# A change to a kernel

A Trainium2 kernel in Tile. Each change is traced through the code before it is run; then its result is given, and at the end why.

## The inputs

From the reference program:

~~~python
D_MODEL = 1024
BATCH = 1
SEQ = 256
DEPTH = 2
N_MEM = 256
HEAD_DIM = 64
N_MEM_HEADS = 4
MEM_WIDTH = N_MEM_HEADS * HEAD_DIM
CONV_WIDTH = D_MODEL - MEM_WIDTH
CONV_K = 3
N_Q_HEADS = CONV_WIDTH // HEAD_DIM
N_KV_HEADS = 4
GROUP = N_Q_HEADS // N_KV_HEADS
Q_WIDTH = N_Q_HEADS * HEAD_DIM
KV_WIDTH = N_KV_HEADS * HEAD_DIM
A_PROJ = 3 * CONV_WIDTH + MEM_WIDTH
B_PROJ = Q_WIDTH + MEM_WIDTH
WINDOW = 128
BLOCK = 128
REL_BUCKETS = 32
REL_MAX_DIST = 128
D_FF = ((8 * D_MODEL + 3 * 256 - 1) // (3 * 256)) * 256
N_A = DEPTH // 2
N_B = DEPTH - N_A
EPS = 1e-5
N_MIXERS = 2
N_ML_LAYERS = (DEPTH + 1) // 2
N_NSA_LAYERS = DEPTH // 2
RMS_EPS = 1e-6
LN_EPS = 1e-6
NEG_INF = -1e30
ML_INNER = 2 * D_MODEL
ML_HEADS = 4
ML_DH = ML_INNER // ML_HEADS
ML_CONV = 4
ML_QKV_BLK = 4
ML_NBLK = ML_INNER // ML_QKV_BLK
ML_CHUNK = 64
NSA_HEADS = 16
NSA_GROUPS = 4
NSA_HPG = NSA_HEADS // NSA_GROUPS
NSA_DK = 64
NSA_DV = 64
NSA_INNER = NSA_HEADS * NSA_DV
ROPE_DIM = NSA_DK // 4
def setup_inputs(seed=0):
    out = dict(first_inputs(seed))
    for name, value in second_inputs(seed + 1).items():
        if name != "x":
            out[name + "_2"] = value
    return out
def setup_inputs(seed=0):
    import zlib
    import numpy as np
    out = dict(_drawn_inputs(seed))
    spreads = {}
    factors = {'kv_norm': 3.934,
     'b_sinks': 6.75,
     'mem_norm': 7.967,
     'ml_conv_b_2': 3.077,
     'ml_ln_w_2': 5.395,
     'ml_skip_2': 8.0,
     'nsa_norm_2': 8.0,
     'nsa_b_gate_2': 8.0,
     'nsa_cmp_pe_2': 4.659,
     'final_norm_2': 2.957}
    for name, (base, spread) in spreads.items():
        noise = np.random.default_rng([zlib.crc32(name.encode()), seed]).standard_normal(out[name].shape)
        drawn = base * np.exp(spread * noise) if base else spread * noise
        out[name] = __import__('jax').numpy.asarray(drawn.astype(out[name].dtype))
    for name, factor in factors.items():
        out[name] = (out[name] * factor).astype(out[name].dtype)
    return out
~~~

## The kernel

This version passes the check below. Parts that the changes do not touch are left out, as marked.

~~~python
from contextlib import ExitStack
import numpy as np
import concourse.bass as bass
import concourse.tile as tile
from concourse import mybir
from concourse.masks import make_identity
from concourse._compat import with_exitstack
F32 = mybir.dt.float32
F32R = mybir.dt.float32r
I32 = mybir.dt.int32
AF = mybir.ActivationFunctionType
OP = mybir.AluOpType
AX = mybir.AxisListType
P = 128
S = 256
D = 1024
NEG = -1.0e30
WARM = 10
RSQ_B = -(0.5 ** (1.0 / 3))
RSQ_A = -((-0.375 * RSQ_B) ** 0.2)
RSQ_GUESS = int(0x5F3759DF + (np.log2(-RSQ_A) - 0.01) * 2 ** 23) - 2 ** 31
def _blocks(name, layer, cols):
    return [(name, layer, np.asarray(cols[i:i + P])) for i in range(0, len(cols), P)]
def _phase_a(blocks):
    out = [("grp", blocks[:4], i) for i in range(4)]
    out += [("blk", b, 0) for b in blocks[4:]]
    return out
def _phase_b(name, layer, nk, rows=None):
    rows = np.arange(nk * P) if rows is None else rows
    out = []
    for h in range(2):
        for i in range(nk // 2):
            out.append(("row", (name, layer, rows[i * 256:(i + 1) * 256],
                                np.arange(512 * h, 512 * h + 512)), i))
    return out
ML_Z_AFTER = ()
OUT_ORDER = [6, 7, 0, 1, 2, 3, 4, 5]
def _phase_k(name, order):
    return [("rowk", (name, 0, k), 0) for k in order]
def _a_in_blocks():
# ... lines 41 to 45 left out
    for i in range(2):
        out.append(q[i]); kinds.append(("q", i))
    out += [c[0], u[0], b[0]]; kinds += [("c", 0), ("u", 0), ("b", 0)]
    for i in range(1, 6):
# ... lines 50 to 52 left out
def _ffn_blocks(layer):
    g = _blocks("w_gate", layer, np.arange(2816))
    u = _blocks("w_up", layer, np.arange(2816))
    out, kinds = [], []
    for i in range(22):
        out += [g[i], u[i]]
        kinds += [("g", i), ("u", i)]
    return out, kinds
def _swa_blocks():
    k = _blocks("w_kv", None, np.arange(256))
    q = _blocks("b_w_q", 0, np.arange(768))
    m = _blocks("b_w_q", 0, np.arange(768, 1024))
    first = m + q[0:2], [("m", 0), ("m", 1), ("q", 0), ("q", 1)]
    return first, (k, [("k", 0), ("k", 1)]), (q[2:], [("q", i) for i in range(2, 6)])
def _ml_blocks():
    x = _blocks("ml_w_in_2", 0, np.arange(2048))
    z = _blocks("ml_w_in_2", 0, np.arange(2048, 4096))
    out, kinds = [], []
    nz = 0
    for i in range(16):
        out.append(x[i]); kinds.append(("x", i))
        if i in ML_Z_AFTER:
            out.append(z[nz]); kinds.append(("z", nz))
            nz += 1
    return out + z[nz:], kinds + [("z", i) for i in range(nz, 16)]
def _nsa_gate_cols():
    h, b = np.meshgrid(np.arange(16), np.arange(3), indexing="xy")
    return (3584 + 3 * h + b).reshape(-1)
def _nsa_blocks():
    def f(a, n):
        return _blocks("nsa_w_in_2", 0, np.arange(a, a + n))
    q, kc, vc = f(0, 1024), f(1024, 256), f(1280, 256)
    ks, kw, z = f(1536, 256), f(2048, 256), f(2560, 1024)
    gate = [("nsa_w_in_2", 0, _nsa_gate_cols())]
    first = kc + vc + ks + kw + gate
    k1 = [(n, i) for n in ("kc", "vc", "ks", "kw") for i in range(2)] + [("g", 0)]
    rest, k2 = [], []
    for i in range(8):
        rest += [q[i], z[i]]
        k2 += [("q", i), ("z", i)]
    return (first, k1), (rest, k2)
def stream():
    out = []
    mk = [("w_mem_kv", l, np.arange(128 * b, 128 * b + 128)) for l in range(2) for b in range(2)]
    out += [("grp", mk, i) for i in range(4)]
    out += [("row2", "w_mem_kv", i) for i in range(4)]
    out += _phase_a(_a_in_blocks()[0])
    out += _phase_b("a_w_out", 0, 8)
    out += _phase_a(_ffn_blocks(0)[0]) + _phase_b("w_down", 0, 22)
    first, kk, rest = _swa_blocks()
    out += _phase_a(first[0])
    out += [("blk", b, 0) for b in kk[0]]
    out += [("row", ("w_kv", None, np.arange(i * 256, i * 256 + 256), np.arange(256, 512)), i)
            for i in range(4)]
    out += [("blk", b, 0) for b in rest[0]]
    out += _phase_k("b_w_out", OUT_ORDER)
    out += _phase_a(_ffn_blocks(1)[0]) + _phase_b("w_down", 1, 22)
    out += _phase_a(_ml_blocks()[0])
    out += _phase_k("ml_w_out_2", range(16))
    first, rest = _nsa_blocks()
    out += _phase_a(first[0])
    vcols = np.concatenate([np.arange(1792, 2048), np.arange(2304, 2560)])
    out += [("row", ("nsa_w_in_2", 0, np.arange(i * 256, i * 256 + 256), vcols), i) for i in range(4)]
    out += [("blk", b, 0) for b in rest[0]]
    out += _phase_k("nsa_w_out_2", range(8))
    return out
# ... lines 119 to 121 left out
    def mat(name, layer):
        a = inputs[name]
        return a if layer is None else a[layer]
# ... lines 125 to 148 left out
_SM = {}
# ... lines 150 to 156 left out
NSM = _n
NGAIN = 72
def lay_small(inputs):
    sm = np.zeros((P, NSM), np.float32)
    def put(name, a):
        o, w = _SM[name]
        a = a.reshape(a.shape[0], -1)
        sm[:a.shape[0], o:o + w] = a
    def feat(v):
        return v.reshape(-1, P).T
# ... lines 167 to 193 left out
def lay_band(rel_bias):
    qi = np.arange(P)[:, None]
    kj = np.arange(2 * P)[None, :]
    dist = qi + P - kj
    ok = (dist >= 0) & (dist < 128)
    dd = np.clip(dist, 1, 127).astype(np.float32)
    large = 16 + (np.log(dd / np.float32(16)) / np.float32(np.log(8.0)) * np.float32(16)).astype(np.int32)
    bucket = np.where(dist < 16, np.clip(dist, 0, 15), np.minimum(large, 31))
    band = np.full((P, 12, 2 * P), NEG, np.float32)
    band.transpose(0, 2, 1)[ok] = rel_bias[bucket[ok]]
    return band
# ... lines 205 to 218 left out
def kernel_body(ctx, tc, ws, xn, memn, small, band, rope, gfin, gfin2,
# ... lines 220 to 225 left out
    def dbg(name, ap):
        if dump is not None and name in dump:
            nc.sync.dma_start(dump[name], ap)
    const = ctx.enter_context(tc.tile_pool(name="const", bufs=1))
    wp = ctx.enter_context(tc.tile_pool(name="wp", bufs=4))
    big = ctx.enter_context(tc.tile_pool(name="big", bufs=1))
    cp = ctx.enter_context(tc.tile_pool(name="cp", bufs=64))
    wk = ctx.enter_context(tc.tile_pool(name="wk", bufs=2))
    sm = ctx.enter_context(tc.tile_pool(name="sm", bufs=8))
    dr = ctx.enter_context(tc.tile_pool(name="dr", bufs=1, space=bass.MemoryType.DRAM))
    ps = ctx.enter_context(tc.tile_pool(name="ps", bufs=1, space=bass.MemoryType.PSUM))
    def bank(tag, name, bufs):
        return ps.tile([P, 512], F32, tag=tag, name=name, bufs=bufs)
    def acc(name="acc"):
        return bank("acc", name, 4)
    def trb(name="trb"):
        return bank("tr", name, 2)
    def att(name="att"):
        return bank("att", name, 2)
    def chunk(name, dt=F32):
        return cp.tile([P, 260], dt, tag="c", name=name)[:, :S]
    def col(name, w=1):
        return sm.tile([P, w], F32, tag="s%d" % w, name=name)
    def load_w(halves=None):
        t = cur[0]
        cur[0] += 1
        raw = wp.tile([P, 1024], F32, tag="raw", name="raw")
        hi = wp.tile([P, 1024], F32R, tag="hi", name="hi")
        lo = wp.tile([P, 1024], F32R, tag="lo", name="lo")
        for s in ([slice(0, 512), slice(512, 1024)] if halves else [slice(0, 1024)]):
            wdma[0] = nc.sync.dma_start(raw[:, s], ws[t][:, s])
            nc.scalar.activation(hi[:, s], raw[:, s], AF.Copy)
            nc.vector.tensor_tensor(lo[:, s], raw[:, s], hi[:, s], op=OP.subtract)
            if halves and s.start == 0:
                halves()
        return specs[t][0], hi, lo
    def load(dst, src):
        with tc.issue_after(wdma[0].ins):
            nc.sync.dma_start(dst, src)
    smt = const.tile([P, NSM], F32, name="smt")
    def sv(name, i=0, n=1, rows=P):
        o = _SM[name][0]
        return smt[:rows, o + i:o + i + n]
    nc.sync.dma_start(smt[:, :NGAIN], small[:, :NGAIN])
    x = [big.tile([P, D], F32, tag="x%d" % tt, name="x%d" % tt) for tt in range(2)]
    mn = [[cp.tile([P, 260], F32, tag="c", name="memn")[:, :S] for _ in range(4)] for tt in range(2)]
    def load_mem(q):
        for tt in range(2):
            nc.sync.dma_start(mn[tt][q], memn[tt * P:(tt + 1) * P, q * S:(q + 1) * S])
    load_mem(0)
    ident = const.tile([P, P], F32, name="ident")
    make_identity(nc, ident)
    def split(src, name, gain=None):
        hi = chunk(name + "h", F32R)
        lo = chunk(name + "l", F32R)
        if gain is None:
            nc.scalar.activation(hi, src, AF.Copy)
            nc.vector.tensor_tensor(lo, src, hi, op=OP.subtract)
        else:
            nc.scalar.activation(hi, src, AF.Copy, scale=gain)
            nc.vector.scalar_tensor_tensor(lo, src, gain, hi, op0=OP.mult, op1=OP.subtract)
        return hi, lo
    def xt_pair():
        hi = big.tile([P, 8, S], F32R, tag="xth", name="xth", bufs=2)
        lo = big.tile([P, 8, S], F32R, tag="xtl", name="xtl", bufs=2)
        return hi, lo
    def split_into(parts):
        for hi, lo, src, gain in parts:
            nc.scalar.activation(hi, src, AF.Copy, scale=gain)
        for hi, lo, src, gain in parts:
            nc.vector.scalar_tensor_tensor(lo, src, gain, hi, op0=OP.mult, op1=OP.subtract)
    def transpose_x(src, tt, half, todo):
        pt = trb("xtp")
        for c in range(4):
            kc = 4 * half + c
            nc.tensor.transpose(pt[:, c * P:(c + 1) * P], src[:, kc * P:(kc + 1) * P], ident)
        s = slice(tt * P, (tt + 1) * P)
        split_into([(pair[0][:, 4 * half + c, s], pair[1][:, 4 * half + c, s], pt[:, c * P:(c + 1) * P],
                     gain[:, 4 * half + c:4 * half + c + 1]) for pair, gain in todo for c in range(4)])
    def sumsq(src, half, ss, scale=1.0):
        junk = cp.tile([P, 512], mybir.dt.bfloat16, tag="c", name="junk")
        nc.scalar.activation(junk, src[:, 512 * half:512 * half + 512], AF.Square, scale=scale,
                             accum_out=ss[:, half:half + 1])
    def rsqrt(v):
        r, t = col("rst"), col("rtm")
        nc.vector.tensor_scalar(r.bitcast(I32), v.bitcast(I32), -0.5, float(RSQ_GUESS),
                                op0=OP.mult, op1=OP.add)
        nc.vector.scalar_tensor_tensor(t, r, v, r, op0=OP.mult, op1=OP.mult)
        nc.vector.scalar_tensor_tensor(t, t, -10.0 / 3 * RSQ_A ** 2, t, op0=OP.add, op1=OP.mult)
        nc.vector.scalar_tensor_tensor(r, t, 5 * RSQ_A ** 4, r, op0=OP.add, op1=OP.mult)
        nc.vector.scalar_tensor_tensor(t, r, v, r, op0=OP.mult, op1=OP.mult)
        nc.vector.scalar_tensor_tensor(r, t, -3 * RSQ_B ** 2, r, op0=OP.add, op1=OP.mult)
        return r
    def mean(ss, eps):
        v = col("var")
        nc.vector.tensor_tensor(v, ss[:, 0:1], ss[:, 1:2], op=OP.add)
        nc.vector.tensor_scalar(v, v, 1.0 / D, eps, op0=OP.mult, op1=OP.add)
        return v
    def bcast_row(cols2, scale8=False):
        pt = trb("rbp")
        for tt in range(2):
            nc.tensor.transpose(pt[:, tt * P:(tt + 1) * P], cols2[tt].to_broadcast([P, P]), ident)
        rb = wk.tile([P, S], F32, tag="rb", name="rb", bufs=2)
        nc.scalar.activation(rb, pt[:, :S], AF.Copy)
        rb8 = None
        if scale8:
            rb8 = wk.tile([P, S], F32, tag="rb8", name="rb8", bufs=2)
            nc.scalar.activation(rb8, pt[:, :S], AF.Copy, scale=0.125)
        return rb, rb8
    def mm3(o, lh, ll, rh, rl, start, stop):
        nc.tensor.matmul(o, lh, rh, start=start, stop=False)
        nc.tensor.matmul(o, lh, rl, start=False, stop=False)
        nc.tensor.matmul(o, ll, rh, start=False, stop=stop)
    jobs = []
    width = [3]
    def tick():
        for g in list(jobs[:width[0]]):
            try:
                next(g)
            except StopIteration:
                jobs.remove(g)
    def drain_to(done):
        while not done():
            tick()
    def proj_a(pair, kinds, evac):
        accs = [acc() for _ in range(4)]
        for i in range(4):
            kind, hi, lo = load_w()
            assert kind == "grp"
            for k2 in range(2):
                kc = 2 * i + k2
                for b in range(4):
                    o = (k2 * 4 + b) * P
                    mm3(accs[b][:, :S], hi[:, o:o + P], lo[:, o:o + P], pair[0][:, kc], pair[1][:, kc],
                        kc == 0, kc == 7)
        for b in range(4):
            evac(kinds[b], accs[b][:, :S])
        proj_blk(pair, kinds[4:6], evac, att)
        proj_blk(pair, kinds[6:], evac)
    def proj_blk(pair, kinds, evac, bank=acc):
        for kd in kinds:
            kind, hi, lo = load_w()
            assert kind == "blk"
            a = bank()
            for kc in range(8):
                mm3(a[:, :S], hi[:, kc * P:kc * P + P], lo[:, kc * P:kc * P + P],
                    pair[0][:, kc], pair[1][:, kc], kc == 0, kc == 7)
            evac(kd, a[:, :S])
            tick()
    def proj_nat(lhs, n, ntile, evac, tail):
        accs = [acc() for _ in range(2)]
        tiles = []
        for i in range(ntile):
            tiles.append(load_w())
        def one(i, tt):
            _, hi, lo = tiles[i]
            for k2 in range(2):
                kc = 2 * i + k2
                lh, ll = lhs(kc)
                o = k2 * 512
                s = slice(tt * P, tt * P + P)
                nc.tensor.matmul(accs[tt][:, :n], lh[:, s], hi[:, o:o + n], start=kc == 0, stop=False)
                nc.tensor.matmul(accs[tt][:, :n], lh[:, s], lo[:, o:o + n], start=False, stop=False)
                nc.tensor.matmul(accs[tt][:, :n], ll[:, s], hi[:, o:o + n], start=False,
                                 stop=kc == 2 * ntile - 1)
# ... lines 391 to 394 left out
        for tt in range(2):
# ... lines 396 to 398 left out
    def residual(lhs, ntile, after, r=None):
        for h in range(2):
            def ev(tt, p, h=h):
                xs = x[tt][:, 512 * h:512 * h + 512]
                if r is None:
                    nc.vector.tensor_tensor(xs, p, xs, op=OP.add)
                else:
                    nc.vector.scalar_tensor_tensor(xs, p, r[tt], xs, op0=OP.mult, op1=OP.add)
                after(tt, h)
            proj_nat(lhs, 512, ntile, ev, min(2, ntile))
    def residual_k(lhs, order, after, tail=2):
        accs = [[acc() for _ in range(2)] for _ in range(2)]
        late = []
        n = len(order)
        for m, kc in enumerate(order):
            drain_to(lambda: lhs[kc] is not None)
            kind, hi, lo = load_w()
            assert kind == "rowk"
            def one(tt, h, m=m, kc=kc, hi=hi, lo=lo):
                s = slice(tt * P, tt * P + P)
                c = slice(512 * h, 512 * h + 512)
                o = accs[tt][h]
                nc.tensor.matmul(o, lhs[kc][0][:, s], hi[:, c], start=m == 0, stop=False)
                nc.tensor.matmul(o, lhs[kc][0][:, s], lo[:, c], start=False, stop=False)
                nc.tensor.matmul(o, lhs[kc][1][:, s], hi[:, c], start=False, stop=m == n - 1)
            if m < n - tail:
                for tt in range(2):
                    for h in range(2):
                        one(tt, h)
                tick()
            else:
                late.append(one)
        for tt in range(2):
            for h in range(2):
                for one in late:
                    one(tt, h)
                xs = x[tt][:, 512 * h:512 * h + 512]
                nc.vector.tensor_tensor(xs, accs[tt][h], xs, op=OP.add)
                after(tt, h)
    class Norm:
        def __init__(self, gain, eps, scale8=False, gain2=None, final=False):
            self.eps, self.scale8, self.final = eps, scale8, final
            self.pair = xt_pair()
            self.todo = [(self.pair, gain)]
            if gain2 is not None:
                self.pair2 = xt_pair()
                self.todo.append((self.pair2, gain2))
            self.ss = [col("ss", 2) for _ in range(2)]
            self.ss2 = [col("ss", 2) for _ in range(2)]
            self.r = [None, None]
            self.v = [None, None]
# ... lines 450 to 470 left out
        def scale_x(self):
            for tt in range(2):
                nc.vector.tensor_scalar(x[tt], x[tt], rsqrt(self.v[tt]), None, op0=OP.mult)
    mpair = xt_pair()
    mss = [col("ss", 4) for _ in range(2)]
    def mem_transpose(q):
        pt = trb("mtp")
        for kc in range(2):
            for tt in range(2):
                o = kc * S + tt * P
                nc.tensor.transpose(pt[:, o:o + P], mn[tt][q][:, kc * P:(kc + 1) * P], ident)
        return pt
    def mem_split(q, pt):
        split_into([(mpair[0][:, 2 * q + kc], mpair[1][:, 2 * q + kc], pt[:, kc * S:(kc + 1) * S],
                     sv("mem_norm", 2 * q + kc)) for kc in range(2)])
    def mem_stats():
        out = []
        for tt in range(2):
            for q in range(4):
                junk = cp.tile([P, 512], mybir.dt.bfloat16, tag="c", name="junk")
                nc.scalar.activation(junk[:, :S], mn[tt][q], AF.Square, accum_out=mss[tt][:, q:q + 1])
            v = col("var")
            nc.vector.tensor_reduce(v, mss[tt], axis=AX.X, op=OP.add)
            nc.vector.tensor_scalar(v, v, 1.0 / D, 1e-5, op0=OP.mult, op1=OP.add)
            out.append(rsqrt(v))
        return out
    MK = [[None, None], [None, None]]
    def ev_mk(kd, p):
        l, b = kd
        t = [chunk("mk") for _ in range(2)]
        for hh in range(2):
            s = slice(64 * hh, 64 * hh + 64)
            o = slice(64 - 64 * hh, 128 - 64 * hh)
            nc.gpsimd.memset(t[hh][o], 0.0)
            nc.vector.tensor_tensor(t[hh][s], p[s], mrb[s], op=OP.mult)
        MK[l][b] = t
    accs = [acc() for _ in range(4)]
    def mem_keys(i, hi, lo):
        for k2 in range(2):
            kc = 2 * i + k2
            for b in range(4):
                o = (k2 * 4 + b) * P
                mm3(accs[b][:, :S], hi[:, o:o + P], lo[:, o:o + P], mpair[0][:, kc], mpair[1][:, kc],
                    kc == 0, kc == 7)
# ... lines 515 to 532 left out
        for tt in range(2):
            nc.sync.dma_start(x[tt], xn[tt * P:(tt + 1) * P])
        mr = mem_stats()
    mrb, _ = bcast_row(mr)
    for b in range(4):
        ev_mk((b // 2, b % 2), accs[b][:, :S])
    MV = {}
    def ev_mv(tt, p):
        for l in range(2):
            MV[tt, l] = chunk("mv")
            nc.scalar.activation(MV[tt, l], p[:, l * S:(l + 1) * S], AF.Copy, scale=mr[tt])
    proj_nat(lambda kc: (mpair[0][:, kc], mpair[1][:, kc]), 512, 4, ev_mv, 0)
    nm0 = Norm(sv("mix0", 0, 8), 1e-5, scale8=True)
    for h in range(2):
        for tt in range(2):
            nm0(tt, h)
    def softmax_tail(pr, sums, extra=None):
        rs = col("rs", 2)
        nc.vector.reciprocal(rs, sums)
        for hh in range(2):
            nc.vector.tensor_scalar(pr[hh], pr[hh], rs[:, hh:hh + 1], None, op0=OP.mult)
    def spread(pr, tt, nkb, pts):
        pt = trb("ptp")
        for kb in range(nkb):
            for hh in range(2):
                o = (kb * 2 + hh) * P
                nc.tensor.transpose(pt[:, o:o + P], pr[hh][:, kb * P:(kb + 1) * P], ident)
        for kb in range(nkb):
            src = pt[:, kb * 256:kb * 256 + 256].rearrange("p (h q) -> p h q", h=2)
            dst = pts[kb]
            if dst.shape[2] == S:
                dst = dst[:, :, tt * P:(tt + 1) * P]
            nc.scalar.activation(dst, src, AF.Copy)
    def wide():
        return wk.tile([P, 2, S], F32, tag="mpt", name="pts", bufs=6)
    def narrow():
        return chunk("ptn").rearrange("p (h q) -> p h q", h=2)
    def mem_attention(qT, l, b, yT):
        prs = []
        for tt in range(2):
            pl = att("mlg")
            mx, sums = col("mx", 2), col("sums", 2)
            pr = [chunk("pr") for _ in range(2)]
            prs.append(pr)
            for hh in range(2):
                nc.tensor.matmul(pl[:, hh * S:(hh + 1) * S], qT[:, tt * P:(tt + 1) * P], MK[l][b][hh],
                                 start=True, stop=True)
            lg = pl.rearrange("p (h k) -> p h k", h=2)
            nc.vector.tensor_reduce(mx, lg, axis=AX.X, op=OP.max, negate=True)
            for hh in range(2):
                nc.scalar.activation(pr[hh], lg[:, hh], AF.Exp, bias=mx[:, hh:hh + 1],
                                     accum_out=sums[:, hh:hh + 1])
            softmax_tail(pr, sums)
            yield
        pts = [wide(), wide()]
        for tt in range(2):
            spread(prs[tt], tt, 2, pts)
            yield
        po = att("mpv")
        for kb in range(2):
            for hh in range(2):
                v = MV[kb, l][:, (2 * b + hh) * 64:(2 * b + hh) * 64 + 64]
                nc.tensor.matmul(po[64 * hh:64 * hh + 64, :S], v, pts[kb][:, hh], start=kb == 0, stop=kb == 1)
        yT[6 + b] = split(po[:, :S], "ym")
    yT = [None] * 8
    tmp = {}
    def ev_a(kd, p):
        k, i = kd
        if k == "q":
            q = chunk("qm")
            nc.vector.tensor_tensor(q, p, nm0.rb8, op=OP.mult)
            jobs.append(mem_attention(q, 0, i, yT))
        elif k == "c":
            c = chunk("cc")
            nc.vector.tensor_tensor(c, p, nm0.rb, op=OP.mult)
            nc.gpsimd.tensor_tensor(c, c, nm0.rb, op=OP.mult)
            tmp["c"] = c
# ... lines 610 to 627 left out
        def ev(kd, p):
            k, i = kd
            t = chunk("ff")
            if k == "g":
                nc.vector.tensor_tensor(t, p, nm.rb, op=OP.mult)
                nc.scalar.activation(t, t, AF.Silu)
                tmp["s"] = t
            else:
                nc.vector.tensor_tensor(t, p, tmp["s"], op=OP.mult)
                gT.append(split(t, "gt"))
# ... lines 638 to 646 left out
    KE = [None] * 4
    KO = [None] * 4
    VN = [None, None]
# ... lines 650 to 670 left out
    nsink = const.tile([P, 12], F32, name="nsink")
    nc.gpsimd.tensor_scalar(nsink, sv("sinks", 0, 12), -1.0, None, op0=OP.mult)
    def swa(i):
        g2 = [(2 * i + hh) // 3 for hh in range(2)]
        prs = []
        for tt in range(2):
# ... lines 677 to 680 left out
            full = [cp.tile([P, 260], F32, tag="c", name="pr") for _ in range(2)]
# ... lines 682 to 695 left out
        pts = [wide(), narrow()]
        for tt in range(2):
# ... lines 698 to 701 left out
        for hh in range(2):
            v = VN[0][:, g2[hh] * 64:g2[hh] * 64 + 64]
            nc.tensor.matmul(po[64 * hh:64 * hh + 64, :S], v, pts[0][:, hh], start=True, stop=False)
        for hh in range(2):
# ... lines 706 to 713 left out
    gft = big.tile([P, D], F32, tag="gf", name="gft", bufs=1)
    load(gft, gfin.to_broadcast([P, D]))
    first, kk, rest = _swa_blocks()
    proj_a(nm1.pair, first[1], ev_b)
    proj_blk(nm1.pair2, kk[1], ev_b)
    def ev_v(tt, p):
        VN[tt] = chunk("vn")
        nc.scalar.activation(VN[tt], p, AF.Copy, scale=nm1.r[tt])
# ... lines 722 to 728 left out
    gml = const.tile([P, 8], F32, name="gml")
    nc.vector.tensor_tensor(gml, sv("fin", 0, 8), sv("mln", 0, 8), op=OP.mult)
    nml = Norm(gml, 1e-5, final=True)
    def w4(name):
        return sv(name, 0, 64).rearrange("p (t i j) -> p t i j", t=4, i=4)
    wif = sv("wif", 0, 384).rearrange("p (s t i g) -> p s t i g", s=3, t=4, i=4)
    AM = const.tile([P, 4, 4, 4], F32, name="am")
    t4 = const.tile([P, 4, 4, 4], F32, name="t4")
# ... lines 737 to 742 left out
    RA = const.tile([P, 16, 4], F32, name="ra")
    dA = dr.tile([4, P, 16], F32, name="da")
    load(dA.rearrange("t n c -> n t c"), AM.rearrange("p t a b -> p t (a b)"))
    load(RA, dA.rearrange("t (k m) (j c) -> (m j) (t k) c", k=4, j=4))
    WF = []
    t8 = const.tile([P, 4, 4, 8], F32, name="t8")
    for s, names in ((0, (("wq", 0), ("wk", 1))), (1, (("wv", 2),))):
        f = const.tile([P, 4, 4, 8], F32, name="f%d" % s)
# ... lines 751 to 759 left out
        d = dr.tile([4, P, 32], F32, name="df%d" % s)
        load(d.rearrange("t n c -> n t c"), f.rearrange("p t j g -> p t (j g)"))
        w = const.tile([P, 16, 32], F32, name="wf%d" % s)
# ... lines 763 to 765 left out
    bmask = const.tile([P, 32], F32, name="bmask")
# ... lines 767 to 771 left out
    def blockdiag(r, c):
        b = chunk("bd")[:, :P]
        nc.gpsimd.tensor_tensor(b.rearrange("p (m j) -> p m j", j=4),
                                bmask.unsqueeze(2).to_broadcast([P, 32, 4]),
                                r[:, c:c + 1, :].to_broadcast([P, 32, 4]), op=OP.mult)
        return b
    sel = const.tile([P, 32], F32, name="sel")
    nc.vector.tensor_reduce(sel, ident.rearrange("p (c r) -> p r c", c=4), axis=AX.X, op=OP.add)
    ones4 = const.tile([4, S], F32, name="ones4")
    nc.gpsimd.memset(ones4, 1.0)
    mskT = const.tile([P, S], F32, name="mskT")
# ... lines 783 to 785 left out
    mskN = const.tile([P, S], F32, name="mskN")
# ... lines 787 to 797 left out
    def ml_head(t):
# ... lines 799 to 806 left out
        for tt in range(2):
# ... lines 808 to 811 left out
            for h in range(2):
                v = cp.tile([P, 260], F32, tag="c", name="vnat")
# ... lines 814 to 828 left out
    def silu2(z):
        th = chunk("th")
        nc.scalar.activation(th, z, AF.Tanh, scale=0.5)
        nc.vector.scalar_tensor_tensor(z, th, 1.0, z, op0=OP.add, op1=OP.mult)
        return z
# ... lines 834 to 861 left out
    RC = const.tile([P, 2, P], F32, name="rc")
    def ml_gates():
# ... lines 864 to 866 left out
        pr = att("gsum")
# ... lines 868 to 885 left out
        nc.scalar.activation(rt[64:68], xf, AF.Exp, scale=-1.0)
        yield
        yield
        pt = trb("rtp")
        for tt in range(2):
            nc.tensor.transpose(pt[:, tt * P:(tt + 1) * P], rt[:, tt * P:(tt + 1) * P], ident)
        nc.scalar.activation(RC, pt[:, :S].rearrange("p (t c) -> p t c", t=2), AF.Copy)
        tmp["gates"] = True
    yml = [None] * 16
    def ml_score(t):
        while "gates" not in tmp:
            yield
        pm = trb("mb")
        for tt in range(2):
            nc.tensor.transpose(pm[:, tt * P:(tt + 1) * P],
# ... lines 901 to 906 left out
        nc.scalar.activation(w1[:, :P], w1[:, :P], AF.Exp, bias=RC[:, 1, t:t + 1])
        yield
        pq = att("qk")
        for c in range(4):
# ... lines 911 to 919 left out
        for tt in range(2):
# ... lines 921 to 926 left out
            st = sm.tile([P, 2, 6], F32, tag="bst", name="bst")
            mv = col("mv", 2)
            full = [cp.tile([P, 260], F32, tag="c", name="hn") for _ in range(2)]
            hn[tt] = [f[:, :256] for f in full]
            rd, den = col("rd"), full[0][:, 256:257]
            for h, n in enumerate((257, 256)):
                nc.scalar.activation(full[h][:, :n], pn[h][:, :n], AF.Copy)
                nc.vector.bn_stats(st[:, h], hn[tt][h])
            nc.vector.bn_aggr(mv, st)
            nc.vector.tensor_scalar(rd, den, -1.0, RC[:, tt, 64 + t:65 + t], op0=OP.mult, op1=OP.max)
            nc.vector.tensor_tensor(rd, den, rd, op=OP.max)
            nc.vector.reciprocal(rd, rd)
            v = col("lv")
            nc.vector.tensor_scalar(v, mv[:, 1:2], rd, rd, op0=OP.mult, op1=OP.mult)
            nc.vector.tensor_scalar(v, v, 1e-6, None, op0=OP.add)
            nc.vector.tensor_tensor(rd, rd, rsqrt(v), op=OP.mult)
            for h in range(2):
                nc.vector.tensor_scalar(hn[tt][h], hn[tt][h], mv[:, 0:1], rd, op0=OP.subtract, op1=OP.mult)
            yield
        for c in range(4 * t, 4 * t + 4):
            nc.scalar.activation(xc[c], xc[c], AF.Copy, scale=sv("mskip", c))
        while sz[4 * t + 3] is None:
            yield
        for hp in range(2):
            pt = trb("htp")
            for ii in range(2):
# ... lines 953 to 962 left out
            for ii, c in enumerate(cs):
                yml[c] = split(ys[ii], "yl")
            yield
    width[0] = 2
    proj_a(nml.pair, _ml_blocks()[1], ev_ml)
    nmn = Norm(sv("nsan", 0, 8), 1e-6, scale8=True)
    residual_k(yml, range(16), nmn)
    dbg("x_ml", x[0])
    w1t = []
    for kv in range(2):
        w1t.append([])
        for m2 in range(8):
            a = chunk("cw1")
            load(a, cw1[:, kv, m2 * 256:m2 * 256 + 256])
            w1t[kv].append(a)
    w2t = const.tile([P, 2, 64], F32, name="w2t")
    load(w2t, cw2)
    rp = const.tile([P, 2, S], F32, name="rp")
    load(rp, rope)
    cmask = const.tile([P, 2, 16], F32, name="cmask")
    nc.gpsimd.memset(cmask, 0.0)
    nc.gpsimd.affine_select(out=cmask, in_=cmask, compare_op=OP.is_ge, fill=NEG, base=-31,
                            pattern=[[P, 2], [-16, 16]], channel_multiplier=1)
    valid = const.tile([P, 1], F32, name="valid")
# ... lines 987 to 989 left out
    KCM = const.tile([P, 4, 2, 16], F32, name="kcm")
    nc.gpsimd.memset(KCM, 0.0)
    VCM = [chunk("vcm") for g in range(4)]
    for g in range(4):
        nc.gpsimd.memset(VCM[g], 0.0)
    KEO = {}
    for br in ("ks", "kw"):
        for g in range(4):
            KEO[br, g] = [chunk("keo"), chunk("keo")]
            nc.gpsimd.memset(KEO[br, g][0][64:128], 0.0)
            nc.gpsimd.memset(KEO[br, g][1][0:64], 0.0)
    kcv = big.tile([P, 8, S], F32, tag="xth", name="kcv", bufs=2)
    KC = {"kc": kcv[:, 0:4], "vc": kcv[:, 4:8]}
    gate = const.tile([P, 2, 48], F32, name="gate")
    VS = {}
    shuf = list(range(32))
    for i in range(8):
        shuf[i], shuf[i + 8] = i + 8, i
    pcm = [const.tile([P, 2, 4, 32], F32, name="pcm%d" % i) for i in range(2)]
    for i in range(2):
        nc.gpsimd.memset(pcm[i], 0.0)
    qn = [None] * 8
    qr = [None] * 8
    szn = [None] * 8
    yn = [None] * 8
    ptc = [None] * 4
    def rope_to(q, outs):
        sh = chunk("sh")
        nc.vector.stream_shuffle(sh, q, shuf)
        nc.gpsimd.tensor_tensor(sh, sh, rp[:, 1], op=OP.mult)
        a = chunk("rcs")
        nc.vector.tensor_tensor(a, q, rp[:, 0], op=OP.mult)
        for o, s in outs:
            nc.vector.tensor_tensor(o, a[s], sh[s], op=OP.add)
    def compress():
        hid = {}
        for kv, name in enumerate(("kc", "vc")):
            ph = att("hid")
            for m4 in range(4):
                X = chunk("X")
                Xv = X.rearrange("p (m g c) -> p m g c", m=4, g=4)
                nc.gpsimd.memset(Xv[:, :, :, 15:16], 0.0)
                for mm in range(4):
                    m = 4 * m4 + mm
                    src = KC[name][:, :, 2 * m:2 * m + 225:16]
                    nc.vector.tensor_scalar(Xv[:, mm, :, 0:15], src, sv("pe", kv * 16 + m), None, op0=OP.add)
                    nc.tensor.matmul(ph[0:64, 0:P], X[:, mm * 64:mm * 64 + 64],
                                     w1t[kv][m // 2][:, (m % 2) * P:(m % 2) * P + P],
                                     start=m == 0, stop=m == 15)
            h = wk.tile([64, P], F32, tag="hid", name="hid", bufs=2)
            th = chunk("th")[0:64, 0:P]
            nc.scalar.activation(th, ph[0:64, 0:P], AF.Tanh, scale=0.5)
            nc.vector.scalar_tensor_tensor(h, th, 1.0, ph[0:64, 0:P], op0=OP.add, op1=OP.mult)
            hid[name] = h
            yield
        for name in ("kc", "vc"):
            pt = trb("hidT")
            nc.tensor.transpose(pt[:, 0:64], hid[name], ident[0:64, 0:64])
            ht = wk.tile([P, 64], F32, tag="hidT", name="hidT", bufs=2)
            nc.scalar.activation(ht, pt[:, 0:64], AF.Copy, scale=0.5)
            hid[name] = ht
        yield
        pk = att("kcmp")
        nc.tensor.matmul(pk[0:64, 0:64], w2t[:, 0], hid["kc"], start=True, stop=True)
        kv4 = pk[0:64, 0:64].rearrange("p (g c) -> p g c", g=4)
        nc.scalar.activation(KCM[0:64, :, 0], kv4, AF.Copy)
        nc.scalar.activation(KCM[64:128, :, 1], kv4, AF.Copy)
        pv = att("vcmp")
        for g in range(4):
            for hh in range(4):
                nc.tensor.matmul(pv[32 * hh:32 * hh + 16, g * 64:g * 64 + 64],
                                 hid["vc"][:, g * 16:g * 16 + 16], w2t[:, 1], start=True, stop=True,
                                 tile_position=(0, 32 * hh))
        for g in range(4):
            for hh in range(4):
                nc.scalar.activation(VCM[g][32 * hh:32 * hh + 16, hh * 64:hh * 64 + 64],
                                     pv[32 * hh:32 * hh + 16, g * 64:g * 64 + 64], AF.Copy)
        tmp["cmp"] = True
    def cmp_group(g):
        while "cmp" not in tmp:
            yield
        pl = att("clg")
        for tt in range(2):
            for pp in range(2):
                o = tt * 64 + pp * 32
                nc.tensor.matmul(pl[:, o:o + 32], qn[2 * g + pp][:, tt * P:(tt + 1) * P],
                                 KCM[:, g].rearrange("p h c -> p (h c)"), start=True, stop=True)
        sc = wk.tile([P, 2, 4, 16], F32, tag="csc", name="csc", bufs=2)
        nc.vector.tensor_tensor(sc, pl[:, 0:P].rearrange("p (t h c) -> p t h c", t=2, h=4),
                                cmask.unsqueeze(2).to_broadcast([P, 2, 4, 16]), op=OP.add)
        mx = sm.tile([P, 2, 4], F32, tag="cmx", name="cmx")
        nc.vector.tensor_reduce(mx, sc, axis=AX.X, op=OP.max)
        nc.vector.tensor_tensor(sc, sc, mx.unsqueeze(3).to_broadcast([P, 2, 4, 16]), op=OP.subtract)
        nc.scalar.activation(sc, sc, AF.Exp)
        su = sm.tile([P, 2, 4], F32, tag="csu", name="csu")
        nc.vector.tensor_reduce(su, sc, axis=AX.X, op=OP.add)
        nc.vector.reciprocal(su, su)
        nc.vector.tensor_tensor(su, su, gate[:, :, 4 * g:4 * g + 4], op=OP.mult)
        pc = pcm[g % 2]
        nc.vector.tensor_tensor(pc[:, :, :, 0:16], sc, su.unsqueeze(3).to_broadcast([P, 2, 4, 16]),
                                op=OP.mult)
        yield
        yield
        pt = trb("ctp")
        for tt in range(2):
            nc.tensor.transpose(pt[:, tt * P:(tt + 1) * P], pc[:, tt].rearrange("p h c -> p (h c)"), ident)
        ptc[g] = chunk("ptc")
        nc.scalar.activation(ptc[g], pt[:, :S], AF.Copy)
    def nsa_pair(i):
        g = i // 2
        prs = {}
        for tt in range(2):
            n = P * (1 + tt)
            for b, br in enumerate(("ks", "kw")):
                pl = att("nlg")
                lg = pl.rearrange("p (h k) -> p h k", h=2)[:, :, :n]
                mx, sums = col("mx", 2), col("sums", 2)
                pr = [chunk("pr")[:, :n] for _ in range(2)]
                prs[b, tt] = pr
                for hh in range(2):
                    nc.tensor.matmul(lg[:, hh], qr[i][:, tt * P:(tt + 1) * P], KEO[br, g][hh][:, :n],
                                     start=True, stop=True)
                for hh in range(2):
                    nc.vector.tensor_tensor_reduce(pr[hh], lg[:, hh], mskN[:, S - n:], -1.0, -NEG,
                                                   OP.add, OP.min, mx[:, hh:hh + 1])
                    nc.scalar.activation(pr[hh], pr[hh], AF.Exp, scale=-1.0, bias=mx[:, hh:hh + 1],
                                         accum_out=sums[:, hh:hh + 1])
                rs = col("rs", 2)
                nc.vector.reciprocal(rs, sums)
                h0 = 16 * (1 + b) + 2 * i
                nc.vector.tensor_tensor(rs, rs, gate[:, tt, h0:h0 + 2], op=OP.mult)
                for hh in range(2):
                    nc.vector.tensor_scalar(pr[hh], pr[hh], rs[:, hh:hh + 1], None, op0=OP.mult)
            yield
        pts = [[wide(), narrow()] for _ in range(2)]
        for tt in range(2):
            for b in range(2):
                spread(prs[b, tt], tt, 1 + tt, pts[b])
            yield
        while ptc[g] is None:
            yield
        po = att("npv")
        nc.tensor.matmul(po[:, :S], VCM[g][:, (i % 2) * P:(i % 2) * P + P], ptc[g], start=True, stop=False)
        for b in range(2):
            for kb in range(2):
                for hh in range(2):
                    v = VS[kb, b][:, g * 64:g * 64 + 64]
                    nc.tensor.matmul(po[64 * hh:64 * hh + 64, kb * P:S], v, pts[b][kb][:, hh],
                                     start=False, stop=(b == 1 and kb == 1))
        y = chunk("yn")
        nc.vector.scalar_tensor_tensor(y, po[:, :S], 0.5, szn[i], op0=OP.mult, op1=OP.mult)
        yn[i] = split(y, "yn")
    def ev_n(kd, p):
        k, i = kd
        rb = nmn.rb
        if k in ("kc", "vc"):
            for g in (2 * i, 2 * i + 1):
                s = slice(64 * (g % 2), 64 * (g % 2) + 64)
                nc.vector.tensor_tensor(KC[k][0:64, g], p[s], rb[s], op=OP.mult)
                nc.vector.tensor_tensor(KC[k][64:128, g, 0:S - 1], p[s, 1:S], rb[s, 1:S], op=OP.mult)
            if k == "vc" and i == 1:
                jobs.append(compress())
        elif k in ("ks", "kw"):
            a = chunk("kra")
            nc.vector.tensor_tensor(a, p, rb, op=OP.mult)
            outs = []
            for g in (2 * i, 2 * i + 1):
                s = slice(64 * (g % 2), 64 * (g % 2) + 64)
                outs += [(KEO[k, g][0][0:64], s), (KEO[k, g][1][64:128], s)]
            rope_to(a, outs)
        elif k == "g":
            gt = chunk("gt")
            nc.vector.tensor_tensor(gt[0:48], p[0:48], rb[0:48], op=OP.mult)
            nc.vector.tensor_scalar(gt[0:48], gt[0:48], sv("bgate", rows=48), None, op0=OP.add)
            nc.scalar.activation(gt[0:48], gt[0:48], AF.Tanh, scale=0.5)
            nc.vector.tensor_scalar(gt[0:48], gt[0:48], 0.5, 0.5, op0=OP.mult, op1=OP.add)
            pt = trb("gtp")
            for tt in range(2):
                nc.tensor.transpose(pt[:, tt * 48:tt * 48 + 48], gt[0:48, tt * P:(tt + 1) * P],
                                    ident[0:48, 0:48])
            nc.scalar.activation(gate, pt[:, 0:96].rearrange("p (t c) -> p t c", t=2), AF.Copy)
            nc.vector.tensor_scalar(gate[:, 0, 0:16], gate[:, 0, 0:16], valid, None, op0=OP.mult)
        elif k == "q":
            qn[i] = chunk("qn")
            nc.vector.tensor_tensor(qn[i], p, nmn.rb8, op=OP.mult)
            qr[i] = chunk("qr")
            rope_to(qn[i], [(qr[i], slice(0, P))])
        else:
            szn[i] = chunk("szn")
            nc.vector.tensor_tensor(szn[i], p, rb, op=OP.mult)
            silu2(szn[i])
            if i % 2:
                jobs.append(cmp_group(i // 2))
                jobs.append(nsa_pair(i - 1))
                jobs.append(nsa_pair(i))
    width[0] = 2
    first, rest = _nsa_blocks()
    proj_a(nmn.pair, first[1], ev_n)
    def ev_vs(tt, p):
        for b in range(2):
            VS[tt, b] = chunk("vs")
            nc.scalar.activation(VS[tt, b], p[:, b * S:(b + 1) * S], AF.Copy, scale=nmn.r[tt])
    proj_nat(lambda kc: (nmn.pair[0][:, kc], nmn.pair[1][:, kc]), 512, 4, ev_vs, 0)
    proj_blk(nmn.pair, rest[1], ev_n)
    gf2 = big.tile([P, D], F32, tag="gf", name="gf2", bufs=1)
    load(gf2, gfin2.to_broadcast([P, D]))
    fss = [col("ss", 2) for _ in range(2)]
    def last(tt, h):
        sumsq(x[tt], h, fss[tt])
        if h == 1:
            r = rsqrt(mean(fss[tt], 1e-6))
            for hh in range(2):
                c = slice(512 * hh, 512 * hh + 512)
                xs = x[tt][:, c]
                nc.gpsimd.tensor_tensor(xs, xs, gf2[:, c], op=OP.mult)
# ... lines 1205 to 1226 left out
def kernel(**inputs):
# ... lines 1228 to 1232 left out
    for name, a in lay_inputs(inputs).items():
        arrays["in_%s_dram" % name] = a
        args.append(nc.dram_tensor("in_%s_dram" % name, a.shape, mybir.dt.from_np(a.dtype),
                                   kind="ExternalInput").ap())
    out = nc.dram_tensor("out_0_dram", (S, D), F32, kind="ExternalOutput").ap()
# ... lines 1238 to 1242 left out
~~~

## The check

Each version is built for the chip and then run in the instruction-level simulator with its race detector on. The run must end, and the outputs must be finite and agree with the reference within bounds. A version can fail by a data race, a semaphore race, a deadlock, NaN or inf, wrong values, a read of memory that it has not written, or a refusal by the build. The simulator fills memory that was never written with NaN and refuses most reads of bytes that still belong to an earlier tile. Tile gives a tile its slot at its first write; tiles of one tag take their slots in the order in which the code first writes them, while other ready work may be reordered; a deadlock over slots is found when the kernel is built.

## Change 1, to the kernel above

~~~diff
--- before.py
+++ after.py
@@ -546,9 +546,11 @@
     for h in range(2):
         for tt in range(2):
             nm0(tt, h)
-    def softmax_tail(pr, sums, extra=None):
+    def softmax_tail(pr, sums, factor=None):
         rs = col("rs", 2)
         nc.vector.reciprocal(rs, sums)
+        if factor is not None:
+            nc.vector.tensor_tensor(rs, rs, factor, op=OP.mult)
         for hh in range(2):
             nc.vector.tensor_scalar(pr[hh], pr[hh], rs[:, hh:hh + 1], None, op0=OP.mult)
     def spread(pr, tt, nkb, pts):
@@ -573,7 +575,7 @@
             pl = att("mlg")
             mx, sums = col("mx", 2), col("sums", 2)
             pr = [chunk("pr") for _ in range(2)]
-            prs.append(pr)
+            prs.append((pr, sums))
             for hh in range(2):
                 nc.tensor.matmul(pl[:, hh * S:(hh + 1) * S], qT[:, tt * P:(tt + 1) * P], MK[l][b][hh],
                                  start=True, stop=True)
@@ -582,11 +584,11 @@
             for hh in range(2):
                 nc.scalar.activation(pr[hh], lg[:, hh], AF.Exp, bias=mx[:, hh:hh + 1],
                                      accum_out=sums[:, hh:hh + 1])
-            softmax_tail(pr, sums)
             yield
         pts = [wide(), wide()]
         for tt in range(2):
-            spread(prs[tt], tt, 2, pts)
+            softmax_tail(*prs[tt])
+            spread(prs[tt][0], tt, 2, pts)
             yield
         po = att("mpv")
         for kb in range(2):
@@ -1105,26 +1107,24 @@
                 lg = pl.rearrange("p (h k) -> p h k", h=2)[:, :, :n]
                 mx, sums = col("mx", 2), col("sums", 2)
                 pr = [chunk("pr")[:, :n] for _ in range(2)]
-                prs[b, tt] = pr
+                prs[b, tt] = pr, sums
                 for hh in range(2):
                     nc.tensor.matmul(lg[:, hh], qr[i][:, tt * P:(tt + 1) * P], KEO[br, g][hh][:, :n],
                                      start=True, stop=True)
                 for hh in range(2):
                     nc.vector.tensor_tensor_reduce(pr[hh], lg[:, hh], mskN[:, S - n:], -1.0, -NEG,
                                                    OP.add, OP.min, mx[:, hh:hh + 1])
+                for hh in range(2):
                     nc.scalar.activation(pr[hh], pr[hh], AF.Exp, scale=-1.0, bias=mx[:, hh:hh + 1],
                                          accum_out=sums[:, hh:hh + 1])
-                rs = col("rs", 2)
-                nc.vector.reciprocal(rs, sums)
+            yield
+        pts = [[wide(), narrow()] for _ in range(2)]
+        for tt in range(2):
+            for b in range(2):
                 h0 = 16 * (1 + b) + 2 * i
-                nc.vector.tensor_tensor(rs, rs, gate[:, tt, h0:h0 + 2], op=OP.mult)
-                for hh in range(2):
-                    nc.vector.tensor_scalar(pr[hh], pr[hh], rs[:, hh:hh + 1], None, op0=OP.mult)
-            yield
-        pts = [[wide(), narrow()] for _ in range(2)]
-        for tt in range(2):
+                softmax_tail(*prs[b, tt], gate[:, tt, h0:h0 + 2])
             for b in range(2):
-                spread(prs[b, tt], tt, 1 + tt, pts[b])
+                spread(prs[b, tt][0], tt, 1 + tt, pts[b])
             yield
         while ptc[g] is None:
             yield
~~~

### Trace

1. The diff, hunk by hunk.
 - `softmax_tail`: parameter `extra` becomes `factor`; with a factor, one `tensor_tensor` multiplies `rs` ([128,2], tag "s2").
 - `mem_attention`, append: `prs` holds `(pr, sums)`.
 - `mem_attention`, tail: `softmax_tail` moves past the yields into the spread loop.
 - `nsa_pair`, logits loop: `prs[b, tt]` holds `pr, sums`; the two Exps follow both reduces; the reciprocal, gate multiply and scaling leave the loop.
 - `nsa_pair`, spread loop: the same work returns as `softmax_tail(*prs[b, tt], gate[...])`, before the spreads.
 Pool tags touched: "s2" (`sums`, `rs`) and "c" (`pr`). No PSUM bank or shape is altered.

2. Is the new call well formed? `softmax_tail(*prs[b, tt], gate[:, tt, h0:h0 + 2])` unpacks to pr, sums, factor. For i=7, b=1: h0 = 32 + 14 = 46, slice 46:48 of 48. The factor is [128,2], fp32, SBUF, as are `rs` and `sums`. The uses `prs[tt][0]` and `prs[b, tt][0]` fetch the pr list. Legal on VectorE. Whether `swa` passes anything in the old `extra` position is in lines left out; nothing is concluded from it.

3. Is `gate` written before its new read? `nc.scalar.activation(gate, ...)` and the `valid` multiply run under k == "g", within `proj_a`, before the `rest` blocks that append any `nsa_pair`. The read only moves later. Closed.

4. Does regrouping the Exps harm `mx`? Each Exp reads `mx[:, hh:hh + 1]`, written by the matching reduce, and `pr[hh]` likewise. Tile places the waits, including the same-engine VectorE read-after-write that the Trainium skill's VectorE page says DRAIN does not protect: `reciprocal(rs, sums)`, then the multiply, then the pointer scalars `rs[:, hh:hh + 1]`. Closed by tracked dependencies on these tiles.

5. Are the values preserved? The order reciprocal, times gate, times pr is kept, and the spread reads `pr` after the scaling. For mem attention the scaling precedes `spread(prs[tt][0], ...)`. Values agree.

6. Do tag "c" lifetimes grow? The `pr` tiles already lived to `spread` after the yields, so their last reader is unchanged. Closed.

7. Do tag "s2" lifetimes grow? `sm` has `bufs=8` and `col(name, 2)` uses tag "s2", so mx, sums, rs, ss and mv share 8 slots. Formerly `sums` died inside its own (tt, b) trip: mx, sums, rs and nothing across a yield. Now `sums` is live until the spread phase, across yields. One `nsa_pair` therefore carries 2 sums after its tt=0 step and 4 after tt=1. The question is how many generators overlap.

8. mem attention first: each job carries at most 2 sums. Layer 0 has two such jobs; in lockstep, at the second step of the second job: 2 + 1 + mx + sums = 5 live. At the tails, 4 sums plus one rs = 5. Below 8. In layer 1, the lines of `swa` are left out, so its use is not counted.

9. Job schedule for the NSA part, with `width[0] = 2`. `compress` is appended at vc1; the four ticks of ks0, ks1, kw0, kw1 finish it (three yields, then the end), leaving the list free. An ml job left just before its end would finish in the first of those ticks and not delay it. The rest blocks go q0 z0 q1 z1 and so on, one tick each, with jobs appended by odd z in `evac` before the tick.
 - z1: appends cmp0, pair0, pair1. Tick: cmp0 step 1, pair0 tt=0.
 - q2: cmp0 step 2, pair0 tt=1.
 - z2: cmp0 ends, pair0 spread 0.
 - q3: pair0 spread 1, pair1 tt=0.
 - z3: appends cmp1, pair2, pair3. pair0 finishes (`ptc[0]` is set), pair1 tt=1.
 - q4: pair1 spread 0, cmp1 step 1.
 - z4: pair1 spread 1, cmp1 step 2.
 - q5: pair1 ends, cmp1 ends. Jobs: pair2, pair3.
 - z5: appends cmp2, pair4, pair5. pair2 tt=0, pair3 tt=0.
 - q6: pair2 tt=1, pair3 tt=1.
 So pair2 and pair3 run in lockstep.

10. "s2" count over z5 and q6, in the order of first writes.
 - After z5: pair2 holds 2 sums, pair3 holds 2; 4 live.
 - q6, pair2, tt=1, b=0: mx and sums give 6; mx ends after the Exps, 5. b=1: 7, then 6.
 - q6, pair3, tt=1, b=0: mx and sums give 8; then 7.
 - b=1: mx gives 8, and `accum_out=sums[...]` needs a ninth slot.
 Can this mx go first? Its last reader is the Exp pair that first writes that same `sums`, so no. Can one of the seven older sums go first? Each one's last reader is `nc.vector.reciprocal(rs, sums)` in a later tick (z6), and that instruction first writes an `rs`, also "s2". First writes of one tag follow code order, so that `rs` stands behind the blocked `sums`; it would need a slot too. Nothing in the cycle can move.

11. Could the earlier pairs avoid this by reordering? Reordering other ready work does not help: the reciprocals may not overtake within the tag. In the old code the same tick had at most mx, sums and rs of one trip live, so eight slots sufficed. The passing kernel is consistent with the count.

12. Weighing: indices, values, gate readiness and operand legality close. The one finding is the slot cycle in "s2" with nine simultaneous tiles against eight, which follows from printed schedule lines and is met on every schedule, when the kernel is built. Remaining uncertainty is the unseen `swa`, which could only add earlier trouble. The forecast is a deadlock over slots.

Verdict before the run: it deadlocks (chance of passing: 4 in 100).

### Result

The version deadlocked.

~~~text
DeadlockException: Deadlock detected!
Tile sums_10850 (needed by I-10857, InstActivation from kernel.py::1118) is waiting for a slot of tag 's2' of pool 'sm' (bufs=8); all of that tag's slots are held by mx_10849, sums_10733, sums_10744, sums_10755, sums_10766, sums_10817, sums_10828, sums_10839.
Tile hi_11347 (needed by I-11350, InstActivation from kernel.py::257) is waiting for a slot of tag 'hi' (without tag= or offset=, a tile's tag is its name) of pool 'wp' (bufs=4); all of that tag's slots are held by hi_11104, hi_11160, hi_11200, hi_11245.
Tile acc_11102 (needed by I-11118, InstMatmult from kernel.py::421) is waiting for a slot of tag 'acc' (without tag= or offset=, a tile's tag is its name) of pool 'ps' (bufs=4); all of that tag's slots are held by acc_11033, acc_11099, acc_11100, acc_11101.
Tile clg_11121 (needed by I-11122, InstMatmult from kernel.py::1077) is waiting for a slot of tag 'att' of pool 'ps' (bufs=2); all of that tag's slots are held by npv_11063, npv_11079.
If the tiles on a line above must be live at the same time, raise bufs= for their tag or give some of them another tag.
  line 1238, in kernel: with _tile.TileContext(nc) as tc:
~~~

## Trying a fix

Step 10 found this: "s2" has bufs=8, held by mx_10849 and seven sums, sums_10733 to sums_10839, while sums_10850 needs a ninth. The hi, acc and clg lines queue behind it. A separate tag for the long-lived `nsa_pair` sums needs two jobs times four slots.

~~~diff
--- before.py
+++ after.py
@@ -1106,5 +1106,6 @@
                 pl = att("nlg")
                 lg = pl.rearrange("p (h k) -> p h k", h=2)[:, :, :n]
-                mx, sums = col("mx", 2), col("sums", 2)
+                mx = col("mx", 2)
+                sums = sm.tile([P, 2], F32, tag="nsum", name="sums", bufs=8)
                 pr = [chunk("pr")[:, :n] for _ in range(2)]
                 prs[b, tt] = pr, sums
~~~

With `width[0] = 2`, two pairs hold at most eight sums, exactly the new tag's slots; `mx` and `rs` keep "s2" and die within their step. The spread phase releases sums before either pair ends. Eight padded [128,2] tiles add 256 bytes per partition, which likely fits. Mem attention peaks at five and stays as it is. The `pr` last readers are unchanged, so a hidden second slot fault is unlikely; left-out pool allocations keep some doubt. Chance of passing: 92 in 100.

The patched version passed the check.

The pass confirms that the slots for `sums` were what stopped the build; the patched version was not run on a chip. It cures the fault and keeps the whole change, with no added order. It gives up space for eight more small tiles and leaves no spare: two pairs in lockstep fill all eight. The sums of `mem_attention` stay in "s2"; the pass does not prove their count of five.

## Why change 1 failed

The rule that decides the case comes from the statement of the check: tiles of one tag are first written in code order. A freeing instruction that comes later in the code than the blocked tile's first write, and itself first writes a tile of the same tag, therefore stands behind the blocked tile, and waiting for it cannot help.

The passing kernel was protected because `nsa_pair` ran the reciprocal and the scaling inside each trip, so none of its `sums` crossed a `yield`.

On a chip. The build stops while the instructions are being ordered, so no program exists and nothing reaches a chip.

The trace in hindsight. Step 10 decided it, on step 9's tick schedule.

Step 10 has one slip. It says of each older `sums` that its last reader is "in a later tick (z6)". That holds for the four tt=0 tiles. The three tt=1 tiles are read after the spread loop's `yield`, in q7. The cycle is unaffected.

The first result reports no earlier stall from the unseen `swa`, which step 12 left in doubt: the blocked "s2" tile belongs to `nsa_pair`. The pass of the patched version also answers step 2's open question, since a `swa` call that the renamed parameter broke would have failed the run.

To carry over. When a change moves a tile's last reader past a `yield`, recount its tag's live tiles over all jobs that have started and not ended, in lockstep or not, including the tile that the freeing instruction itself must write.
